# A change to a kernel

A Trainium2 kernel in raw Bass. Each change is traced through the code before it is run; then its result is given, and at the end why.

## The inputs

From the reference program:

~~~python
D_MODEL = 1024
BATCH = 1
SEQ = 256
DEPTH = 1
GRID_W = 64
HEAD_DIM = 64
NA_HEADS = 8
NA_KH_MAX = 8
NA_KW = 16
NA_WIDTH = NA_HEADS * HEAD_DIM
SWA_Q_HEADS = 8
SWA_KV_HEADS = 2
SWA_WINDOW = 128
SWA_BLOCK = 128
SWA_Q_WIDTH = SWA_Q_HEADS * HEAD_DIM
SWA_KV_WIDTH = SWA_KV_HEADS * HEAD_DIM
ROPE_THETA = 500000.0
ROPE_DIM = HEAD_DIM // 4
D_FF = 4 * D_MODEL
IN_WIDTH = 3 * NA_WIDTH + SWA_Q_WIDTH + 2 * SWA_KV_WIDTH + 2 * D_MODEL
IN_SPLITS = [
    NA_WIDTH,
    2 * NA_WIDTH,
    3 * NA_WIDTH,
    3 * NA_WIDTH + SWA_Q_WIDTH,
    3 * NA_WIDTH + SWA_Q_WIDTH + SWA_KV_WIDTH,
    3 * NA_WIDTH + SWA_Q_WIDTH + 2 * SWA_KV_WIDTH,
    3 * NA_WIDTH + SWA_Q_WIDTH + 2 * SWA_KV_WIDTH + D_MODEL,
]
DEEPNORM_ALPHA = (2.0 * DEPTH) ** 0.25
DEEPNORM_BETA = (8.0 * DEPTH) ** -0.25
LN_EPS = 1e-5
MASK_VALUE = -1e30
DEPTH_2 = 2
N_A = DEPTH_2 // 2
N_B = DEPTH_2 - N_A
POOL_WINDOWS = (2, 4, 8, 16)
N_POOL_GROUPS = len(POOL_WINDOWS)
N_KV_HEADS = 4
WINDOW = 128
def setup_inputs(seed=0):
    out = dict(first_inputs(seed))
    for name, value in second_inputs(seed + 1).items():
        if name != "x":
            out[name + "_2"] = value
    return out
def setup_inputs(seed=0):
    import zlib
    import numpy as np
    out = dict(_drawn_inputs(seed))
    spreads = {}
    factors = {'b_in': 6.442,
     'na_rpb': 8.0,
     'swa_sink': 8.0,
     'w_branch_swa': 2.695,
     'b_ff1': 3.956,
     'sinks_2': 3.289,
     'ffn_conv_b_2': 3.724}
    for name, (base, spread) in spreads.items():
        noise = np.random.default_rng([zlib.crc32(name.encode()), seed]).standard_normal(out[name].shape)
        drawn = base * np.exp(spread * noise) if base else spread * noise
        out[name] = __import__('jax').numpy.asarray(drawn.astype(out[name].dtype))
    for name, factor in factors.items():
        out[name] = (out[name] * factor).astype(out[name].dtype)
    return out
~~~

## The kernel

This version passes the check below. Parts that the changes do not touch are left out, as marked.

~~~python
from contextlib import ExitStack
import numpy as np
import concourse.bass as bass
from concourse import mybir
F32 = mybir.dt.float32
F32R = mybir.dt.float32r
BF16 = mybir.dt.bfloat16
I32 = mybir.dt.int32
ALU = mybir.AluOpType
ACT = mybir.ActivationFunctionType
AX_X = mybir.AxisListType.X
P = 128
T = 256
TT = T // P
D = 1024
DC = D // P
HD = 64
# ... lines 18 to 25 left out
ALPHA = float(2.0 ** 0.25)
# ... lines 27 to 30 left out
POOL_WINDOWS = (2, 4, 8, 16)
BAND0 = P + POOL_WINDOWS[-1]
BAND_W = BAND0 + P
UNIT = 2048
UC = UNIT // DC
WIDE = UNIT // 2
RING = 3
U_QKV = 0
U_GATE = U_QKV + 9
U_VALUE = U_QKV + 4
U_BRANCH = U_GATE + 8
U_WOUT = U_BRANCH + 4
U_FF = U_WOUT + 4
PAIRS1 = F1 // (2 * P)
U_POOL = U_FF + 2 * PAIRS1
U_GLU0 = U_POOL + 1
PAIRS2 = F2 // (2 * P)
U_KV = U_GLU0 + 3 * PAIRS2
U_Q = U_KV + 2
U_WO = U_Q + 4
U_GLU1 = U_WO + 4
N_UNITS = U_GLU1 + 3 * PAIRS2
SWAPS = {U_BRANCH + 1: U_BRANCH + 2, U_BRANCH + 2: U_BRANCH + 1, U_FF + 2 * PAIRS1 - 4: U_FF + 2 * PAIRS1 - 3, U_FF + 2 * PAIRS1 - 3: U_FF + 2 * PAIRS1 - 4}
# ... lines 54 to 61 stand in the diff
    if j == PAIRS2 - 1:
        return base + 3 * j - 2, base + 3 * j - 1
# ... lines 64 to 74 left out
def output_tile_units():
    units = list(range(U_QKV, U_BRANCH))
# ... lines 77 to 83 stand in the diff
    return 2 <= j < PAIRS1 - 2
FF_JOINT = PAIRS1 - 4
FF_JOINT_UNITS = [U_FF + 2 * j - 1 for j in range(PAIRS1) if ff_joint(j)]
FF_LAST_UNITS = [U_FF + 2 * PAIRS1 - 5, U_FF + 2 * PAIRS1 - 4]
def reads_before(n):
    if n in FF_JOINT_UNITS:
        return UP_INDEX[n]
    if n in FF_LAST_UNITS:
        return UP_INDEX[FF_LAST_UNITS[0]]
    return max([UP_INDEX[m] + 1 for m in UP_INDEX if m < n and glu_kind(m) == glu_kind(n)], default=0)
GATES_PAUSE = (1, 8)
OUT_MOST = 2
LN1, LN2, MIXPRE0, MIXPOST0, FFNPRE0, FFNPOST0, MIXPRE1, MIXPOST1, FFNPRE1, FFNPOST1 = range(10)
# ... lines 97 to 102 stand in the diff
         (FFNPRE1, BOTH),
         (FFNPOST1, 0), (FFNPOST1, 1)]
ROOT = {root: i for i, root in enumerate(ROOTS)}
HALF = D // 2
# ... lines 107 to 110 left out
X_LN0, X_O1, X_MIXED, X_LN1, X_POOL, X_FFN0, X_KV, X_Q, X_O2, X_FFN1 = range(10)
# ... lines 112 to 125 left out
    at, out = 0, {}
# ... lines 127 to 137 left out
        self.eng, self.sem, self.n, self.offset = eng, sem, 0, 0
    def link(self, ins):
        ins.then_inc(self.sem, 1)
        self.n += 1
        self.eng.wait_ge(self.sem, self.n + self.offset)
# ... lines 143 to 156 left out
class Looped:
    def __init__(self, i, ups, pairs):
        self.i, self.ups, self.pairs = i, ups, pairs
# ... lines 160 to 163 left out
    def up(self, q):
# ... lines 165 to 167 left out
STRAIGHT = Straight()
GLU_ROUNDS = (PAIRS2 - 5) // 2
def build(nc, x, w_stream, params, consts, bands, rpb, positions, out):
    ctx = ExitStack()
    with ctx:
        def sb(name, shape, dt=F32):
            return ctx.enter_context(nc.sbuf_tensor(name, shape, dt))
        def sem(name):
            return ctx.enter_context(nc.semaphore(name))
# ... lines 177 to 180 left out
        x_hi = [x_both[s][:, :, 0, :] for s in range(2)]
        x_lo = [x_both[s][:, :, 1, :] for s in range(2)]
# ... lines 183 to 187 left out
        ident = sb("ident", [P, P])
# ... lines 189 to 191 left out
        neg_sink1 = sb("neg_sink1", [P, HEADS_SWA])
        neg_sink2 = sb("neg_sink2", [P, HEADS_2])
        ident_bf = sb("ident_bf", [P, P], BF16)
# ... lines 195 to 207 stand in the diff
        stat = sb("stat", [P, 11, 8])
        square_sums = sb("square_sums", [P, 10, TT * 4])
        moments6 = sb("moments6", [P, TT, 2 * 6])
# ... lines 211 to 236 left out
        xn_tok = gates[:, 8:16, :].rearrange("p (t c) n -> p t (c n)", t=TT)
        pos_i = probs[0][:, 0:T].bitcast(I32)
# ... lines 239 to 250 stand in the diff
        def hi_of(n):
            return far_hi[n] if n in far_hi else w_hi[n % RING][:, :]
        def lo_of(n):
            return far_lo[n] if n in far_lo else w_lo[n % RING][:, :]
        def wide(w, c):
            return w.rearrange("p (h c n) -> p h c n", h=2, c=4)[:, :, c % 4, :]
# ... lines 257 to 264 stand in the diff
            both = ups[:, (2, 0)[kind]:(2, 0)[kind] + 2, :]
            return both[:, :, 0:T], both[:, :, T:2 * T]
        na_bank = [down[0], down[1], up[2], up[0]]
# ... lines 268 to 274 left out
        w_hi_ready = sem("w_hi_ready")
        w_lo_ready = sem("w_lo_ready")
        unit_done = sem("unit_done")
        up_read = sem("up_read")
        x_hi_ready = sem("x_hi_ready")
        x_ready = sem("x_ready")
# ... lines 281 to 288 left out
        trig_ready = sem("trig_ready")
# ... lines 290 to 318 left out
        rstd_ready = sem("rstd_ready")
        rows_done = sem("rows_done")
        rows_ready = sem("rows_ready")
        band_landed = sem("band_landed")
# ... lines 323 to 328 stand in the diff
        s_ready = sem("s_ready")
# ... lines 330 to 347 left out
        kv_lo_ready = sem("kv_lo_ready")
# ... lines 349 to 361 left out
        def ccol(name, c=0, n=1):
            return con[:, CON[name] + c:CON[name] + c + n]
        def shifted(handle, width, offset):
            return bass.AP(handle[:, :].tensor, offset + P, [[width, P], [-P, 2], [1, T]])
        def pair_view(ap):
            return ap.rearrange("p (t n) -> p t n", t=2)
        def twice(ap):
            return ap.unsqueeze(1).to_broadcast([P, 2, T])
# ... lines 370 to 373 left out
        def hi_ready(fill, c):
            return hi_count[fill] + (c // 2 if fill == X_MIXED else c) + 1
# ... lines 376 to 392 left out
        def _(sp):
# ... lines 394 to 399 left out
            def load_bias(rr):
                at = GRID_ROWS - 3 - rr
                sp.dma_start(bias_na[rr * GRID_W:(rr + 1) * GRID_W, :, :],
# ... lines 403 to 409 stand in the diff
                        sp.dma_start(w32[n % RING][:, :].rearrange("p (h n) -> p h n", h=2),
                                     w_stream[at:at + 2, :, part:part + WIDE].rearrange("h p n -> p h n"))\
# ... lines 412 to 506 left out
                def product(at, j, j0):
                    pool.wait_ge(gelu_ready, at.pair(j + 1))
                    pool.wait_ge(conv_ready, at.pair(j + 1))
                    if j > j0:
                        pool.wait_ge(mid_ready, PAIRS1 + at.pair(j))
                    g.tensor_tensor(glu_m, glu_g, glu_c[1], ALU.mult).then_inc(mid_f32, 1)
# ... lines 513 to 530 left out
        def _(act):
# ... lines 532 to 541 left out
            def next_split(at, n):
                if n + RING < N_UNITS:
                    split(at, n + RING)
# ... lines 545 to 808 left out
            for c in range(DC):
                if c % 4 == 0:
                    act.wait_ge(x_turned, 4 * TURN[FFNPOST0] + c // 2 + 2)
                a.activation(x_hi[X_KV % 2][:, c, P:T], turned_token(c, 1), ACT.Copy, scale=pcol("kv_g", c))\
                    .then_inc(x_hi_ready, 1)
            for t in range(TT):
                for q in range(2):
                    act.wait_ge(x_new, 4 * POST.index(FFNPOST0) + 2 * t + q + 1)
                    mean_square(MIXPRE1, t, q, tok(res, t, q), pre_squared)
            for c in range(DC):
                if c % 4 == 0:
                    act.wait_ge(x_ready, DC * X_KV + c + 4)
                a.activation(pair_view(x_hi[X_Q % 2][:, c, :]), turned_tokens(c), ACT.Copy, scale=pcol("mix_pre1", c))\
                    .then_inc(x_hi_ready, 1)
            spans2 = [(0, P), (P, P + T)]
# ... lines 824 to 832 stand in the diff
                act.wait_ge(pt_done, g - 2)
                for t, (lo, hi) in enumerate(spans2):
                    ins = a.activation(probs[g % 3][:, lo:hi], down[h % 2][:, lo:hi], ACT.Exp,
# ... lines 836 to 838 left out
            def sinks2(p):
# ... lines 840 to 858 stand in the diff
            next_split(STRAIGHT, U_Q + 1)
            for p in range(8):
                probs_out(16 + 2 * p, P + T)
                if p + 1 < 8:
                    exps2(2 * p + 2)
# ... lines 864 to 871 stand in the diff
            for t in range(TT):
                for q in range(2):
                    act.wait_ge(*((wo_done, q + 1) if t == 0 else (unit_done, U_WO + q + 3)))
# ... lines 875 to 879 left out
            act.wait_ge(x_new, 4 * POST.index(FFNPOST1) + 4)
            act.dma_start(out[P:T, HALF + HALF // 2:D], res[:, 1, HALF + HALF // 2:D]).then_inc(out_stored, 16)
        @block.tensor
        def _(pe):
            m = nc.tensor.matmul
            def product(out_ap, w_cols, slot, xh, xl, first, last):
                m(out_ap, w_hi[slot][:, w_cols:w_cols + P], xl, start=first, stop=False, skip_group_check=True)
                m(out_ap, w_hi[slot][:, w_cols:w_cols + P], xh, start=False, stop=False, skip_group_check=True)
                return m(out_ap, w_lo[slot][:, w_cols:w_cols + P], xh, start=False, stop=last, skip_group_check=True)
# ... lines 889 to 892 left out
            def wide_product(out_ap, xh, xl, hi, lo, c):
                m(out_ap, xl, wide(hi, c), start=(c == 0), stop=False, skip_group_check=True)
                m(out_ap, xh, wide(hi, c), start=False, stop=False, skip_group_check=True)
                return m(out_ap, xh, wide(lo, c), start=False, stop=(c == DC - 1), skip_group_check=True)
            def tile(at, n, t, fill, chunks_from=None):
                s = n % RING
                if t == 0:
                    pe.wait_ge(w_lo_ready, at.unit(n + 1))
                    if reads_before(n):
                        pe.wait_ge(up_read, at.up(reads_before(n)))
                for c in range(DC):
                    if chunks_from is not None and t == 0:
                        pe.wait_ge(x_ready, chunks_from + c + 1)
                    ins = product(up[s][:, t * T:(t + 1) * T], c * UC + t * P, s, x_hi[fill % 2][:, c, :],
                                  x_lo[fill % 2][:, c, :], c == 0, c == DC - 1)
                if t == 1:
                    ins.then_inc(unit_done, 1)
            def first_unit(n, fill, low="with", ahead_of_low=None, second_halves=None):
                s = n % RING
                pe.wait_ge(*((w_lo_ready, n + 1) if low == "with" else (w_hi_ready, n + 1)))
                if reads_before(n):
                    pe.wait_ge(up_read, reads_before(n))
                def term(w, x, c, first, last):
                    for t in range(2):
                        ins = m(up[s][:, t * T:(t + 1) * T], w[:, c * UC + t * P:c * UC + (t + 1) * P], x[:, c, :],
                                start=(first and c == 0 and t == 0), stop=(last and c == DC - 1), skip_group_check=True)
                    return ins
                for c in range(DC):
                    if c % 2 == 0 or fill != X_MIXED:
                        pe.wait_ge(x_hi_ready, hi_ready(fill, c))
                    term(hi_of(n), x_hi[fill % 2], c, True, False)
                    if low == "with":
                        term(lo_of(n), x_hi[fill % 2], c, False, False)
                    if second_halves is not None and c == 1:
                        second_halves()
                if low == "second":
                    pe.wait_ge(w_lo_ready, n + 1)
                    for c in range(DC):
                        term(lo_of(n), x_hi[fill % 2], c, False, False)
                for c in range(DC):
                    pe.wait_ge(x_ready, DC * fill + c + 1)
                    ins = term(hi_of(n), x_lo[fill % 2], c, False, low != "last")
                if ahead_of_low is not None:
                    ahead_of_low()
                if low == "last":
                    pe.wait_ge(w_lo_ready, n + 1)
                    for c in range(DC):
                        ins = term(lo_of(n), x_hi[fill % 2], c, False, True)
                ins.then_inc(unit_done, 1)
# ... lines 942 to 1030 left out
            def last_sums_by_bank(n, pairs):
                for t in range(TT):
                    for q in range(2):
                        for k, (slot, ready) in enumerate(pairs):
# ... lines 1035 to 1041 left out
                            if (t, q) == (1, 1):
                                ins.then_inc(unit_done, 1)
                        if (t, q) != (1, 1):
                            ins.then_inc(down_done, 1)
            def sum_unit(at, n, j, slots, first):
                s = n % RING
                pe.wait_ge(w_lo_ready, at.unit(n + 1))
# ... lines 1049 to 1053 left out
                                                slice(c * D + q * HALF, c * D + (q + 1) * HALF), s,
                                                first and c == 0, False)
# ... lines 1056 to 1065 stand in the diff
                for _ in range(count):
                    m(bank[:, 0:P + T], ident_bf[:, :], mask2_bf[:, :], start=True, stop=True, skip_group_check=True)
# ... lines 1068 to 1070 left out
            def turn_half(source, t, q, last, whole=None):
                for c in range(4 * q, 4 * q + 4):
                    if whole is not None and c == 4 * q + 2:
                        pe.wait_ge(*whole)
# ... lines 1075 to 1261 left out
            pe.wait_ge(up_read, U_BRANCH)
# ... lines 1263 to 1266 left out
            def wout_tile(n, t):
                s, (part, q) = n % RING, divmod(n - U_WOUT, 2)
                pe.wait_ge(w_lo_ready, n + 1)
                for c in range(4 * part, 4 * part + 4):
                    pe.wait_ge(x_ready, DC * X_MIXED + c + 1)
# ... lines 1272 to 1277 stand in the diff
            for n in (U_WOUT + 2, U_WOUT + 3):
                wout_tile(n, 0).then_inc(wout_done, 1)
            for n in (U_WOUT + 2, U_WOUT + 3):
# ... lines 1281 to 1287 stand in the diff
                        turn_half(s_tok, t, q, False)
            pe.wait_ge(ln1_part, 1)
# ... lines 1290 to 1367 left out
            def glu(base, fill, k_pre, k_post):
                layer = (U_GLU0, U_GLU1).index(base)
                first_glu_units(base, fill, k_pre, k_post)
                def units(at, j):
# ... lines 1372 to 1389 left out
            def turn_token(t, q):
                pe.wait_ge(x_new, 4 * POST.index(FFNPOST0) + 2 * t + q + 1)
                for c in range(4 * q, 4 * q + 4):
                    ins = nc.tensor.transpose(turned_token(c, t), res[:, t, c * P:(c + 1) * P], ident[:, :])
                    if t and c % 2:
# ... lines 1395 to 1443 stand in the diff
                else:
# ... lines 1445 to 1450 left out
                for half in range(2):
                    m(down[half][:, 0:P + T], ident_bf[:, :], mask2_bf[:, :], start=False, stop=True,
                      skip_group_check=True).then_inc(s_done, 1)
            def attend2(h):
                def v(half, kc):
                    kv = 2 * (h // 8) + half
                    return v_tok2[:, kc, kv * HD:(kv + 1) * HD]
                attend_pair(16 + h, h // 2, X_O2, v, causal_attend)
# ... lines 1459 to 1465 stand in the diff
                if t == 1 and c % 4 == 3:
                    ins.then_inc(unit_done, 1)
# ... lines 1468 to 1470 left out
            OUT_SECOND = {2: (0, 1), 3: (0, 2), 4: (0, 3), 5: (0, 4), 6: (0, 5), 7: (0, 6)}
# ... lines 1472 to 1516 stand in the diff
                for q in range(2):
# ... lines 1518 to 1522 left out
        def _(dve):
            v = nc.vector
            chain = Chain(dve, dve_chain)
            def split(at, n):
                s = n % RING
                dve.wait_ge(w_hi_ready, at.unit(n + 1))
                v.tensor_tensor(lo_of(n), w32[s][:, :], hi_of(n).bitcast(F32), ALU.subtract).then_inc(w_lo_ready, 1)
            def next_split(at, n):
                if n + RING < N_UNITS:
                    split(at, n + RING)
# ... lines 1533 to 1584 left out
            def rotate(r, bank, tiles, count, cos, sin):
                dve.wait_ge(rot_done, r)
                src = bank[:, 0:count * T].rearrange("p (t n) -> p t n", t=count)
                t_ = tmp_rot[r % 2][:, 0:count, :]
                v.tensor_tensor(t_, src, sin.unsqueeze(1).to_broadcast([P, count, T]), ALU.mult).then_inc(rot_read, 1)
                chain.link(v.tensor_tensor(proj[:, tiles:tiles + count, :], proj[:, tiles:tiles + count, :],
                                           cos.unsqueeze(1).to_broadcast([P, count, T]), ALU.mult))
                dve.wait_ge(rot_read, r)
                v.tensor_tensor(proj[:, tiles:tiles + count, :], proj[:, tiles:tiles + count, :], t_, ALU.add)\
                    .then_inc(rot_ready, 1)
# ... lines 1595 to 1600 left out
            for n in range(U_QKV, U_GATE - 1):
# ... lines 1602 to 1606 left out
                if n == U_QKV + 1:
                    dve.wait_ge(vec_turned, 1)
                    v.tensor_copy(vec_rows[:, :], aux[:, 0:P]).then_inc(vec_copied, 1)
                if n == U_QKV + 2:
                    dve.wait_ge(const_ready, 1)
# ... lines 1612 to 1618 stand in the diff
                    rotate(1, down[0], 12, 2, ccol("cos1", 0, T), ccol("sin1", 0, T))
            def scores_out(h, bias, spans, neg_sink, width):
# ... lines 1621 to 1623 left out
                dst, src = scores[h % 2][:, 0:width], down[h % 2][:, 0:width]
                if width == 2 * T:
                    dst, src = pair_view(dst), pair_view(src)
# ... lines 1627 to 1640 left out
            def denominators(h, with_sink):
                dve.wait_ge(p_ready, h + 1)
                src = small[:, 1, 2 * h:2 * h + 2]
                if with_sink:
                    chain.link(v.tensor_tensor(small[:, 3, 2 * h:2 * h + 2], src, small[:, 2, 2 * h:2 * h + 2], ALU.add))
                    src = small[:, 3, 2 * h:2 * h + 2]
# ... lines 1647 to 1696 left out
            def mixed(half):
# ... lines 1698 to 1704 left out
                for gr in range(2 * half, 2 * half + 2):
                    dve.wait_ge(x_hi_ready, hi_count[X_MIXED] + gr + 1)
                    v.scalar_tensor_tensor(out=x_lo[X_MIXED % 2][:, 2 * gr:2 * gr + 2, :],
                                           in0=raw[:, 2 * gr:2 * gr + 2, :], scalar=0.5,
                                           in1=x_hi[X_MIXED % 2][:, 2 * gr:2 * gr + 2, :].bitcast(F32),
                                           op0=ALU.mult, op1=ALU.subtract).then_inc(x_ready, 2)
# ... lines 1711 to 1715 left out
            next_split(STRAIGHT, U_BRANCH + 2)
# ... lines 1717 to 1725 stand in the diff
                    out_, a_, b_ = stat[:, k, 0:TT], sums[:, :, 0], sums[:, :, 1]
                else:
                    out_, a_, b_ = stat[:, k, t:t + 1], sums[:, t, 0:1], sums[:, t, 1:2]
                dve.wait_ge(*count)
                v.scalar_tensor_tensor(out=out_, in0=a_, scalar=RMS_EPS, in1=b_, op0=ALU.add, op1=ALU.add)\
                    .then_inc(var_ready, 1)
            def lower(fills):
                for name, which in fills:
                    for c in range(DC):
                        dve.wait_ge(x_hi_ready, hi_count[which] + (c | 1) + 1)
# ... lines 1736 to 1798 left out
            def scale_pool_weights():
                dve.wait_ge(w_landed[U_POOL % RING], STRAIGHT.landed(U_POOL))
# ... lines 1801 to 1803 left out
                v.tensor_tensor(w, w, gain.to_broadcast([P, len(POOL_WINDOWS), 2, UC]), ALU.mult).then_inc(pool_w_scaled, 1)
            relu_square(STRAIGHT, 0)
# ... lines 1806 to 1811 stand in the diff
                    ff_units(at, j)
            ff_units(STRAIGHT, PAIRS1 - 3)
# ... lines 1814 to 1823 left out
            def scale_later_band():
                dve.wait_ge(rstd_ready, ROOT[MIXPRE0, 1] + 1)
                part = band_parts[:, :, BAND0:BAND_W]
# ... lines 1827 to 1899 left out
            def glu_pair(at, base, layer, j, k_pre):
                first = PAIRS2 * layer
                units = glu_ups(base, j)
                ends = j == PAIRS2 - 1
                for kind in range(2):
                    n = units[kind]
                    upper, u = glu_halves(kind)[0], glu_u[kind][:, :, 2:T + 2]
                    if joint(j):
                        dve.wait_ge(low_copied, FF_JOINT + 2 * at.pair(j) + kind - 1 + layer * JOINT_UNITS)
                        chain.link(v.tensor_tensor(u, upper, pair_view(probs[kind][:, :]), ALU.add))
# ... lines 1910 to 1916 stand in the diff
                        next_split(at, units[kind])
                    dve.wait_ge(conv_first, 2 * at.pair(first + j) + kind + 1)
                    dve.wait_ge(up_read, at.up(UP_INDEX[n] + 1))
# ... lines 1920 to 1960 left out
            for t in range(TT):
                for c in range(DC):
                    dve.wait_ge(*((x_hi_ready, hi_count[X_KV] + (c | 3) + 1) if t else (kv_hi_ready, (c | 3) + 1)))
                    v.scalar_tensor_tensor(out=x_lo[X_KV % 2][:, c, t * P:(t + 1) * P], in0=turned_token(c, t),
                                           scalar=pcol("kv_g", c), in1=x_hi[X_KV % 2][:, c, t * P:(t + 1) * P].bitcast(F32),
                                           op0=ALU.mult, op1=ALU.subtract).then_inc(x_ready if t else kv_lo_ready, 1)
            dve.wait_ge(w_lo_ready, U_GLU0 + 3 * PAIRS2 + 1)
            next_split(STRAIGHT, U_GLU0 + 3 * PAIRS2 - 2)
            variance(MIXPRE1, BOTH, (pre_squared, 4 * PRE.index(MIXPRE1) + 8))
            for c in range(DC):
                dve.wait_ge(x_hi_ready, hi_count[X_Q] + (c | 3) + 1)
                v.scalar_tensor_tensor(out=pair_view(x_lo[X_Q % 2][:, c, :]), in0=turned_tokens(c),
# ... lines 1973 to 1986 stand in the diff
                for t, (lo, hi) in enumerate(((0, P), (P, P + T))):
                    ins = v.tensor_reduce(small[:, 0, 2 * g + t:2 * g + t + 1], down[h % 2][:, lo:hi], AX_X, ALU.max,
                                          negate=True)
                chain.link(ins)
                v.tensor_scalar(small[:, 0, 2 * g:2 * g + 2], small[:, 0, 2 * g:2 * g + 2], SCALE, neg_sink2[:, h:h + 1],
                                ALU.mult, ALU.min).then_inc(negmax_ready, 1)
            def sinks2(p):
                g = 16 + 2 * p
                dve.wait_ge(negmax_ready, g + 2)
                v.tensor_tensor(small[:, 2, 2 * g:2 * g + 4].rearrange("p (h t) -> p h t", h=2),
                                small[:, 0, 2 * g:2 * g + 4].rearrange("p (h t) -> p h t", h=2),
                                pcol("sink2", 2 * p, 2).unsqueeze(2).to_broadcast([P, 2, 2]), ALU.add).then_inc(sink_added, 1)
            def totals(p):
                for h in (2 * p, 2 * p + 1):
                    if h == 2 * p:
# ... lines 2002 to 2008 stand in the diff
            next_split(STRAIGHT, U_Q)
            totals(0)
            for p in range(8):
                if p and p != BETWEEN_MAXIMA:
                    attention_out(X_O2, p - 1)
                if p + 1 < 8:
                    maxima(2 * p + 2)
                    if p == BETWEEN_MAXIMA:
# ... lines 2017 to 2030 stand in the diff
            mix_sums(MIXPOST1, wo_bank, row_b, 1, (row_b_landed, 32))
# ... lines 2032 to 2038 left out
def weight_stream(i):
# ... lines 2040 to 2053 left out
    units = list(columns(w_in))
    swa = i["w_branch_swa"][0][head_columns(SWA_ORDER)]
    for half in range(2):
# ... lines 2057 to 2075 left out
        rows = np.concatenate([i["ffn_conv_w_2"][layer], i["ffn_conv_b_2"][layer][None]])
# ... lines 2077 to 2098 left out
    half = HD // 8
# ... lines 2100 to 2106 left out
    table = {
        "na_mask": masked((ck >= start) & (ck < start + KW)),
        "swa_mask": masked(np.abs(j - p) <= 128),
        "mask2": masked((p - k2 >= 0) & (p - k2 < 128)),
        "cos1": np.cos(ang), "sin1": np.sin(ang) * np.where(d < half, -1.0, 1.0),
        "perm1": eye[partner1].T, "perm2": eye[partner2].T,
# ... lines 2113 to 2124 left out
    first = rpb.shape[1] // 2 - (GRID_ROWS - 1)
# ... lines 2126 to 2146 left out
~~~

## The check

Each version is built for the chip and then run in the instruction-level simulator with its race detector on. The run must end, and the outputs must be finite and agree with the reference within bounds. A version can fail by a data race, a semaphore race, a deadlock, NaN or inf, wrong values, a read of memory that it has not written, or a refusal by the build. The simulator fills memory that was never written with NaN and refuses most reads of bytes that still belong to an earlier tile.

## Change 1, to the kernel above

~~~diff
--- before.py
+++ after.py
@@ -54,8 +54,7 @@
 for _base in (U_GLU0, U_GLU1):
     _at = _base + 3 * (PAIRS2 - 2) + 1
     SWAPS.update({_at: _at + 1, _at + 1: _at + 2, _at + 2: _at})
-SWAPS.update({U_KV: U_KV + 1, U_KV + 1: U_KV})
-STREAM_BREAKS = ((U_BRANCH + 1, U_FF), (U_FF + 2 * PAIRS1 - 4, U_POOL), (U_GLU0 + 3 * PAIRS2 - 5, U_Q), (U_WO, U_GLU1), (U_GLU1 + 3 * PAIRS2 - 5, N_UNITS))
+STREAM_BREAKS = ((U_BRANCH + 1, U_FF), (U_FF + 2 * PAIRS1 - 4, U_POOL), (U_GLU0 + 3 * PAIRS2 - 5, U_GLU1), (U_GLU1 + 3 * PAIRS2 - 5, N_UNITS))
 def stream_unit(n):
     return SWAPS.get(n, n)
 def glu_ups(base, j):
@@ -77,7 +76,6 @@
     units += [U_FF] + [U_FF + 1 + 2 * j for j in range(PAIRS1 - 2)] + [U_FF + 2 * PAIRS1 - 4]
     for base in (U_GLU0, U_GLU1):
         units += [n for j in range(PAIRS2) for n in glu_ups(base, j)]
-    units += list(range(U_KV, U_WO))
     return sorted(units)
 UP_INDEX = {n: q for q, n in enumerate(output_tile_units())}
 def ff_joint(j):
@@ -97,6 +95,7 @@
 S_LN0 = 10
 POST = (MIXPOST0, FFNPOST0, MIXPOST1, FFNPOST1)
 PRE = (FFNPRE0, MIXPRE1, FFNPRE1)
+ROWS = (FFNPRE0, FFNPRE1)
 BOTH = TT
 ROOTS = [(LN1, 0), (LN1, 1), (LN2, 0), (MIXPRE0, 0), (LN2, 1), (MIXPRE0, 1), (MIXPOST0, 0), (MIXPOST0, 1),
          (FFNPRE0, BOTH), (FFNPOST0, 0), (FFNPOST0, 1), (MIXPRE1, BOTH), (MIXPOST1, 0), (MIXPOST1, 1),
@@ -195,13 +194,14 @@
         mask2_bf = sb("mask2_bf", [P, P + T], BF16)
         cos2 = sb("cos2", [P, T])
         sin2 = sb("sin2", [P, T])
+        turns2 = sb("turns2", [P, TT, 2, HD])
         res = sb("res", [P, TT, D])
         proj = sb("proj", [P, 18, T])
         raw = proj[:, 0:DC, :]
         s_tok = proj[:, 0:DC, :].rearrange("p (t c) n -> p t (c n)", t=TT)
         h_feat = proj[:, DC:2 * DC, :]
         pre_junk = [proj[:, c, :].bitcast(BF16) for c in (8, 9, 16, 17)]
-        rows = [sb(f"rows{s}", [P, T]) for s in range(2)]
+        rows = sb("rows", [P, T])
         vec_cols = sb("vec_cols", [P, P])
         vec_rows = sb("vec_rows", [P, P])
         vec_store = nc.dram_tensor("vec_store", (N_VECTORS * D,), F32, kind="Internal").ap()
@@ -239,12 +239,17 @@
         tmp_rot = [gates[:, 12:14, :], gates[:, 14:16, :]]
         angle = [scores[0][:, 0:T], scores[0][:, T:2 * T], scores[1][:, 0:T], scores[1][:, T:2 * T]]
         v_tok2 = v_tok[:, :, 0:4 * HD]
+        rotated = [proj[:, a:a + 2, :] for a in (2, 12, 14, 16, 12)]
         ups = ctx.enter_context(nc.psum_tensor("ups", [P, RING + 1, 2 * T], F32))
         up = [ups[:, b, :] for b in (0, 2, 3)]
         aux = ups[:, 1, :]
         downs = ctx.enter_context(nc.psum_tensor("downs", [P, 4, 2 * T], F32))
         down = [downs[:, b, :] for b in (0, 2, 1, 3)]
-        wo_bank = [[up[U_WO % RING], up[(U_WO + 1) % RING]], [aux, up[(U_WO + 2) % RING]]]
+        kv_bank = [ups[:, 2, :], ups[:, 3, :]]
+        query_bank = [ups[:, 0, :], ups[:, 1, :]]
+        wide_bank = [ups[:, 2, :], ups[:, 3, :]]
+        turned_bank = [down[0], down[1], ups[:, 0, :], ups[:, 1, :], ups[:, 0, :]]
+        wo_bank = [[ups[:, 2, :], ups[:, 1, :]], [ups[:, 3, :], ups[:, 0, :]]]
         far_hi = {U_WO + 2: x_both[X_Q % 2][:, 0:DC // 2, :, :].rearrange("p c s n -> p (c s n)")}
         far_lo = {U_WO + 2: x_both[X_Q % 2][:, DC // 2:DC, :, :].rearrange("p c s n -> p (c s n)")}
         slot_free = {U_WO + 2: U_WO, U_GLU1 + 1: U_WO}
@@ -257,8 +262,6 @@
         diff = [*up, aux]
         value_bank = [up[U_VALUE % RING], up[(U_VALUE + 1) % RING]]
         wout_bank = [[down[0], down[1]], [up[2], up[0]]]
-        def row_bank(k):
-            return aux if k == MIXPRE1 else down[0]
         def glu_bank(kind, t):
             return ups[:, (2, 0)[kind] + t, :]
         def glu_halves(kind):
@@ -323,6 +326,14 @@
         rot_done = sem("rot_done")
         rot_read = sem("rot_read")
         rot_ready = sem("rot_ready")
+        sin_signed = sem("sin_signed")
+        tables_turned = sem("tables_turned")
+        v2_ready = sem("v2_ready")
+        wide_done = sem("wide_done")
+        qk_read = sem("qk_read")
+        qk_rotated = sem("qk_rotated")
+        qk_turned = sem("qk_turned")
+        qk_ready = sem("qk_ready")
         v_turned = sem("v_turned")
         v_ready = sem("v_ready")
         s_done = sem("s_done")
@@ -403,7 +414,7 @@
                              rpb[:, :, at * GRID_W:(at + BIAS_ROWS) * GRID_W]).then_inc(bias_landed, 16)
             def load_unit(n):
                 sp.wait_ge(w_lo_ready, n - RING + 1)
-                for first, count in ((U_VALUE, 2), (U_WOUT, 4), (U_WO, 4)):
+                for first, count in ((U_VALUE, 2), (U_WOUT, 4), (U_KV, 2), (U_Q + 2, 2), (U_WO, 4)):
                     if first <= n < first + count:
                         tiles = count // 2
                         at, part = first + (n - first) % tiles * 2, (n - first) // tiles * WIDE
@@ -824,9 +835,9 @@
             ACT_SPLITS = {0: U_Q + 2, 2: U_Q + 3, 4: U_WO, 5: U_WO + 1, 6: U_WO + 2}
             def sink2(h):
                 return pcol("sink2", h)
-            def projected(n, tiles):
-                act.wait_ge(unit_done, n + 1)
-                a.activation(proj[:, tiles:tiles + 2, :], pair_view(up[n % RING][:, :]), ACT.Copy).then_inc(up_read, 1)
+            def turned_copy(i, tiles):
+                act.wait_ge(qk_turned, i + 1)
+                a.activation(proj[:, tiles:tiles + 2, :], pair_view(turned_bank[i][:, :]), ACT.Copy).then_inc(qk_ready, 1)
             def exps2(h):
                 g = 16 + h
                 act.wait_ge(negmax_ready, g + 1)
@@ -840,19 +851,18 @@
                 g = 16 + 2 * p
                 act.wait_ge(sink_added, p + 1)
                 a.activation(small[:, 2, 2 * g:2 * g + 4], small[:, 2, 2 * g:2 * g + 4], ACT.Exp).then_inc(sink_ready, 1)
-            act.wait_ge(unit_done, U_KV + 1)
-            act.wait_ge(rstd_ready, ROOT[MIXPRE1, BOTH] + 1)
-            for kc in range(TT):
-                ins = a.activation(v_tok2[:, kc, :], up[U_KV % RING][:, kc * UC:(kc + 1) * UC], ACT.Copy,
-                                   scale=stat[:, MIXPRE1, 2 + kc:3 + kc])
-            ins.then_inc(up_read, 1)
             next_split(STRAIGHT, U_KV - 1)
             next_split(STRAIGHT, U_KV)
-            projected(U_KV + 1, 0)
             next_split(STRAIGHT, U_KV + 1)
-            projected(U_Q, 4)
+            act.wait_ge(rstd_ready, ROOT[MIXPRE1, BOTH] + 1)
+            act.wait_ge(qk_read, 1)
+            for kc in range(TT):
+                ins = a.activation(v_tok2[:, kc, :], kv_bank[kc][:, UC:2 * UC], ACT.Copy,
+                                   scale=stat[:, MIXPRE1, 2 + kc:3 + kc])
+            ins.then_inc(v2_ready, 1)
+            turned_copy(0, 0)
             next_split(STRAIGHT, U_Q)
-            projected(U_Q + 1, 6)
+            turned_copy(1, 4)
             exps2(0)
             exps2(1)
             sinks2(0)
@@ -864,8 +874,11 @@
                     exps2(2 * p + 3)
                     sinks2(p + 1)
                 probs_out(16 + 2 * p + 1, P + T)
-                if p < 2:
-                    projected(U_Q + 2 + p, 8 + 2 * p)
+                if p == 0:
+                    turned_copy(2, 6)
+                if p == 2:
+                    turned_copy(3, 8)
+                    turned_copy(4, 10)
                 if p in ACT_SPLITS:
                     next_split(STRAIGHT, ACT_SPLITS[p])
                 attention_out(16 + 2 * p + 1, X_O2, p)
@@ -1056,10 +1069,10 @@
                 ins.then_inc(unit_done, 1)
             def spread(k):
                 pe.wait_ge(rstd_ready, ROOT[k, BOTH] + 1)
-                if PRE.index(k):
-                    pe.wait_ge(rows_ready, PRE.index(k))
+                if ROWS.index(k):
+                    pe.wait_ge(rows_ready, ROWS.index(k))
                 for t in range(TT):
-                    ins = m(row_bank(k)[:, t * P:(t + 1) * P], stat[:, k, 2 + t:3 + t].to_broadcast([P, P]), ident[:, :],
+                    ins = m(down[0][:, t * P:(t + 1) * P], stat[:, k, 2 + t:3 + t].to_broadcast([P, P]), ident[:, :],
                             start=True, stop=True, skip_group_check=True)
                 ins.then_inc(rows_done, 1)
             def keep_busy(bank, count):
@@ -1272,6 +1285,14 @@
                     ins = wide_product(wout_bank[t][q][:, :], xm_hi[:, c, t * P:(t + 1) * P], xm_lo[:, c, t * P:(t + 1) * P],
                                        w_hi[s][:, :], w_lo[s][:, :], c)
                 return ins
+            def turn_tables():
+                pe.wait_ge(trig_ready, 2)
+                pe.wait_ge(sin_signed, 1)
+                for t in range(TT):
+                    for k, table in enumerate((cos2, sin2)):
+                        at = (2 * t + k) * P
+                        ins = nc.tensor.transpose(aux[:, at:at + P], table[:, t * P:(t + 1) * P], ident[:, :])
+                ins.then_inc(tables_turned, 1)
             for n in (U_WOUT, U_WOUT + 1):
                 wout_tile(n, 0)
                 wout_tile(n, 1).then_inc(unit_done, 1)
@@ -1281,7 +1302,8 @@
                 wout_tile(n, 1).then_inc(unit_done, 1)
             for t in range(TT):
                 if t:
-                    keep_busy(up[1], 11)
+                    turn_tables()
+                    keep_busy(up[1], 8)
                 else:
                     for q in range(2):
                         pe.wait_ge(ln1_ready, q + 1)
@@ -1395,49 +1417,92 @@
                         ins.then_inc(x_turned, 1)
                 if t == 0:
                     ins.then_inc(kv_turned, 1)
-            def value_term(t, c, x, w):
-                return m(up[U_KV % RING][:, t * UC:(t + 1) * UC], x[X_KV % 2][:, c, t * P:(t + 1) * P],
-                         w[:, c * UC:(c + 1) * UC], start=(t == 0 and c == 0 and x is x_hi and w is v_hi),
-                         stop=(c == DC - 1 and x is x_lo), skip_group_check=True)
-            v_hi, v_lo = hi_of(U_KV), lo_of(U_KV)
+            def kv_term(t, c, x, w, start=False, stop=False):
+                return m(kv_bank[t][:, :], x[X_KV % 2][:, c, t * P:(t + 1) * P], wide(w(U_KV + c // 4), c), start=start,
+                         stop=stop, skip_group_check=True)
+            def kv_upper(t, c):
+                if c == 4:
+                    pe.wait_ge(w_hi_ready, U_KV + 2)
+                kv_term(t, c, x_hi, hi_of, start=(c == 0))
+                if c < 4:
+                    kv_term(t, c, x_hi, lo_of)
             turn_token(0, 0)
             turn_token(0, 1)
             pe.wait_ge(w_lo_ready, U_KV + 1)
-            pe.wait_ge(up_read, reads_before(U_KV))
+            pe.wait_ge(up_read, UP_INDEX[U_GLU1])
             for c in range(DC):
                 pe.wait_ge(kv_hi_ready, c + 1)
-                value_term(0, c, x_hi, v_hi)
-                value_term(0, c, x_hi, v_lo)
+                kv_upper(0, c)
             turn_token(1, 0)
             turn_token(1, 1)
             for c in range(DC):
                 pe.wait_ge(x_hi_ready, hi_ready(X_KV, c))
-                value_term(1, c, x_hi, v_hi)
-                value_term(1, c, x_hi, v_lo)
+                kv_upper(1, c)
+            for part in range(2):
+                for t in range(TT):
+                    for c in range(4 * part, 4 * part + 4):
+                        pe.wait_ge(*((x_ready, DC * X_KV + c + 1) if t else (kv_lo_ready, c + 1)))
+                        ins = kv_term(t, c, x_lo, hi_of)
+                if part == 0:
+                    ins.then_inc(unit_done, 1)
+            pe.wait_ge(w_lo_ready, U_KV + 2)
+            for t in range(TT):
+                for c in range(4, DC):
+                    ins = kv_term(t, c, x_hi, lo_of, stop=(c == DC - 1))
+            ins.then_inc(unit_done, 1)
+            def turn_rotated(i):
+                pe.wait_ge(qk_rotated, i + 1)
+                for f in range(2):
+                    for t in range(TT):
+                        ins = nc.tensor.transpose(turned_bank[i][:, f * T + t * P:f * T + (t + 1) * P],
+                                                  rotated[i][:, t, f * P:(f + 1) * P], ident[:, :])
+                ins.then_inc(qk_turned, 1)
+            def turn_rotated_wide(t):
+                pe.wait_ge(qk_rotated, 4 + t)
+                if t == 0:
+                    pe.wait_ge(qk_ready, 3)
+                whole = rotated[3 + t].rearrange("p a n -> p (a n)")
+                for f in range(4):
+                    ins = nc.tensor.transpose(turned_bank[3 + f // 2][:, f % 2 * T + t * P:f % 2 * T + (t + 1) * P],
+                                              whole[:, f * P:(f + 1) * P], ident[:, :])
+                    if t and f % 2:
+                        ins.then_inc(qk_turned, 1)
+            def query_term(n, t, c, x, w, start=False, stop=False):
+                return m(query_bank[n - U_Q][:, t * UC:(t + 1) * UC], x[X_Q % 2][:, c, t * P:(t + 1) * P],
+                         w(n)[:, c * UC:(c + 1) * UC], start=start, stop=stop, skip_group_check=True)
+            def query_tile(n, t):
+                if t == 0:
+                    pe.wait_ge(w_lo_ready, n + 1)
+                for c in range(DC):
+                    query_term(n, t, c, x_lo, hi_of, start=(t == 0 and c == 0))
+                    query_term(n, t, c, x_hi, hi_of)
+                    ins = query_term(n, t, c, x_hi, lo_of, stop=(c == DC - 1))
+                if t == 1:
+                    ins.then_inc(unit_done, 1)
+            pe.wait_ge(w_hi_ready, U_Q + 1)
             for c in range(DC):
-                pe.wait_ge(kv_lo_ready, c + 1)
-                value_term(0, c, x_lo, v_hi)
+                pe.wait_ge(x_hi_ready, hi_ready(X_Q, c))
+                for t in range(TT):
+                    query_term(U_Q, t, c, x_hi, hi_of, start=(t == 0 and c == 0))
             for c in range(DC):
-                pe.wait_ge(x_ready, DC * X_KV + c + 1)
-                ins = value_term(1, c, x_lo, v_hi)
+                pe.wait_ge(x_ready, DC * X_Q + c + 1)
+                for t in range(TT):
+                    query_term(U_Q, t, c, x_lo, hi_of)
+            turn_rotated(0)
+            pe.wait_ge(w_lo_ready, U_Q + 1)
+            for c in range(DC):
+                for t in range(TT):
+                    ins = query_term(U_Q, t, c, x_hi, lo_of, stop=(c == DC - 1))
             ins.then_inc(unit_done, 1)
-            def partners(n, first_tile):
-                pe.wait_ge(up_read, UP_INDEX[n] + 1)
-                for t in range(2):
-                    ins = m(up[n % RING][:, t * T:(t + 1) * T], ccol("perm2", 0, P), proj[:, first_tile + t, :],
-                            start=(t == 0), stop=True, skip_group_check=True)
-                ins.then_inc(rot_done, 1)
-            first_unit(U_KV + 1, X_KV, "last", lambda: spread(MIXPRE1))
-            first_unit(U_Q, X_Q, "last", lambda: partners(U_KV + 1, 0))
-            tile(STRAIGHT, U_Q + 1, 0, X_Q)
-            partners(U_Q, 4)
-            tile(STRAIGHT, U_Q + 1, 1, X_Q)
+            query_tile(U_Q + 1, 0)
+            turn_rotated(1)
+            query_tile(U_Q + 1, 1)
             causal = [(0, 0, P), (P, 1, T)]
             causal_turn = [(0, 0), (P, P), (2 * P, 2 * P)]
             causal_attend = [(0, 0, T, 0), (1, T, P, P)]
             def score2(h):
                 if h % 4 == 0:
-                    pe.wait_ge(rot_ready, 3 + 2 + h // 4)
+                    pe.wait_ge(qk_ready, 2 + h // 4)
                 if h == 0:
                     pe.wait_ge(x_new, 4 * POST.index(FFNPOST0) + 4)
                     pe.wait_ge(mask_ready, 1)
@@ -1459,7 +1524,7 @@
             def out_chunk(q, c, t):
                 n = U_WO + c // 4 * 2 + q
                 pe.wait_ge(w_lo_ready, n + 1)
-                pe.wait_ge(rot_read, (6, 8)[q])
+                pe.wait_ge(*((qk_ready, 5) if q else (qk_read, 5)))
                 pe.wait_ge(x_ready, DC * X_O2 + c + 1)
                 ins = wide_product(wo_bank[t][q][:, :], x_hi[X_O2 % 2][:, c, t * P:(t + 1) * P],
                                    x_lo[X_O2 % 2][:, c, t * P:(t + 1) * P], hi_of(n), lo_of(n), c)
@@ -1472,45 +1537,43 @@
             def out_pair(q, c):
                 for t in range(TT):
                     out_chunk(q, c, t)
-            def query_half(t, half):
-                n = U_Q + 3
-                s = n % RING
-                if t == 0 and half == 0:
-                    pe.wait_ge(w_lo_ready, n + 1)
-                    pe.wait_ge(up_read, reads_before(n))
-                for c in range(4 * half, 4 * half + 4):
-                    ins = product(up[s][:, t * T:(t + 1) * T], c * UC + t * P, s, x_hi[X_Q % 2][:, c, :],
-                                  x_lo[X_Q % 2][:, c, :], c == 0, c == DC - 1)
-                if t == 1 and half == 1:
+            def wide_queries(t, first, last):
+                n = U_Q + 2 + first // 4
+                pe.wait_ge(w_lo_ready, n + 1)
+                for c in range(first, last):
+                    ins = wide_product(wide_bank[t][:, :], x_hi[X_Q % 2][:, c, t * P:(t + 1) * P],
+                                       x_lo[X_Q % 2][:, c, t * P:(t + 1) * P], hi_of(n), lo_of(n), c)
+                if t == 1 and last % 4 == 0:
                     ins.then_inc(unit_done, 1)
+                elif last == DC:
+                    ins.then_inc(wide_done, 1)
             score2(0)
-            pe.wait_ge(rot_read, 4)
-            tile(STRAIGHT, U_Q + 2, 0, X_Q)
-            partners(U_Q + 1, 6)
+            pe.wait_ge(qk_read, 1)
+            pe.wait_ge(v2_ready, 1)
+            wide_queries(0, 0, 4)
             for p in range(8):
                 if p + 1 < 8:
                     score2(2 * p + 2)
                 if p == 0:
-                    tile(STRAIGHT, U_Q + 2, 1, X_Q)
-                    pe.wait_ge(up_read, UP_INDEX[U_KV] + 1)
-                if p == 1:
-                    partners(U_Q + 2, 8)
+                    wide_queries(1, 0, 4)
                 if p == 2:
-                    partners(U_Q + 3, 10)
+                    turn_rotated_wide(0)
                 if p == 3:
                     out_pair(1, 0)
                 turn(16 + 2 * p, causal_turn)
-                if p == 0:
-                    pe.wait_ge(rot_read, 5)
                 if p < 2:
-                    query_half(p, 0)
+                    wide_queries(p, 4, 6)
                 else:
                     out_pair(*OUT_FIRST[p])
                 turn(16 + 2 * p + 1, causal_turn)
+                if p == 0:
+                    turn_rotated(2)
                 if p < 2:
-                    query_half(p, 1)
+                    wide_queries(p, 6, 8)
                 else:
                     out_pair(*OUT_SECOND[p])
+                if p == 2:
+                    turn_rotated_wide(1)
                 attend2(2 * p)
             out_pair(1, DC - 2)
             for t in range(TT):
@@ -1612,7 +1675,7 @@
                     v.tensor_copy(ident_bf[:, :], ident[:, :])
                     v.tensor_copy(mask2_bf[:, :], ccol("mask2", 0, P + T)).then_inc(mask_ready, 1)
                     dve.wait_ge(trig_ready, 2)
-                    chain.link(v.tensor_scalar(sin2[:, :], sin2[:, :], ccol("sign2"), None, ALU.mult))
+                    v.tensor_scalar(sin2[:, :], sin2[:, :], ccol("sign2"), None, ALU.mult).then_inc(sin_signed, 1)
                 if n in (U_QKV + 4, U_QKV + 5):
                     first_base(n - U_QKV - 4)
                 if n == U_QKV + 6:
@@ -1717,9 +1780,9 @@
             mixed(1)
             next_split(STRAIGHT, U_BRANCH + 3)
             def rows_out(k):
-                dve.wait_ge(rows_done, PRE.index(k) + 1)
-                v.tensor_copy(rows[k % 2][:, 0:T], row_bank(k)[:, 0:T]).then_inc(rows_ready, 1)
-                dve.wait_ge(rows_ready, PRE.index(k) + 1)
+                dve.wait_ge(rows_done, ROWS.index(k) + 1)
+                v.tensor_copy(rows[:, 0:T], down[0][:, 0:T]).then_inc(rows_ready, 1)
+                dve.wait_ge(rows_ready, ROWS.index(k) + 1)
             def variance(k, t, count):
                 sums = sums_of(k)
                 if t == BOTH:
@@ -1806,6 +1869,8 @@
             next_split(STRAIGHT, U_FF)
             for j in range(1, 4):
                 ff_units(STRAIGHT, j)
+            dve.wait_ge(tables_turned, 1)
+            chain.link(v.tensor_copy(turns2[:, :, :, :], aux.rearrange("p (t k n) -> p t k n", t=TT, k=2)[:, :, :, 0:HD]))
             with dve.Fori(0, (PAIRS1 - 7) // 3) as i:
                 at = Looped(i, 3, 3)
                 for j in range(4, 7):
@@ -1910,7 +1975,7 @@
                         upper = u
                     else:
                         dve.wait_ge(unit_done, at.unit(n + 1))
-                    v.tensor_tensor(u, upper, twice(rows[k_pre % 2][:, 0:T]), ALU.mult).then_inc(up_read, 1)
+                    v.tensor_tensor(u, upper, twice(rows[:, 0:T]), ALU.mult).then_inc(up_read, 1)
                     if n == base:
                         next_split(at, n - 1)
                     if not (ends and kind):
@@ -1973,14 +2038,38 @@
                                        scalar=pcol("mix_pre1", c), in1=pair_view(x_hi[X_Q % 2][:, c, :]).bitcast(F32),
                                        op0=ALU.mult, op1=ALU.subtract).then_inc(x_ready, 1)
             next_split(STRAIGHT, U_GLU0 + 3 * PAIRS2 - 1)
+            dve.wait_ge(rstd_ready, ROOT[MIXPRE1, BOTH] + 1)
+            for t in range(TT):
+                ins = v.tensor_scalar(turns2[:, t, :, :], turns2[:, t, :, :], stat[:, MIXPRE1, 2 + t:3 + t], None, ALU.mult)
+            chain.link(ins)
+            def turn_table(t0, tiles, k, heads, first, last):
+                return turns2[:, t0:t0 + tiles, k, first:last].unsqueeze(2).to_broadcast([P, tiles, heads, last - first])
+            def rotate_tokens(i, src, t0, tiles, heads):
+                def by_head(ap):
+                    return ap.rearrange("p t (h d) -> p t h d", d=HD)
+                half = HD // 2
+                shape = dict(t=tiles)
+                flat = tmp_rot[i % 2].rearrange("p a n -> p (a n)").rearrange("p (t n) -> p t n", **shape)
+                dst = rotated[i].rearrange("p a n -> p (a n)").rearrange("p (t n) -> p t n", **shape)
+                for first in (0, half):
+                    v.tensor_tensor(by_head(flat)[:, :, :, first:first + half],
+                                    by_head(src)[:, :, :, half - first:HD - first],
+                                    turn_table(t0, tiles, 1, heads, first, first + half), ALU.mult)
+                v.tensor_tensor(by_head(dst), by_head(src), turn_table(t0, tiles, 0, heads, 0, HD), ALU.mult)\
+                    .then_inc(qk_read, 1)
+                dve.wait_ge(qk_read, i + 1)
+                v.tensor_tensor(dst, dst, flat, ALU.add).then_inc(qk_rotated, 1)
+            def rotate_query(i):
+                dve.wait_ge(unit_done, U_Q + i)
+                rotate_tokens(i, pair_view(query_bank[i - 1][:, :]), 0, TT, 4)
+            def rotate_wide(t):
+                dve.wait_ge(*((unit_done, U_Q + 4) if t else (wide_done, 1)))
+                rotate_tokens(3 + t, wide_bank[t][:, :].unsqueeze(1), t, 1, 8)
+            dve.wait_ge(unit_done, U_KV + 2)
+            rotate_tokens(0, ups[:, 2:4, 0:UC], 0, TT, 4)
             next_split(STRAIGHT, U_KV)
-            rows_out(MIXPRE1)
-            for table in (cos2, sin2):
-                ins = v.tensor_tensor(table[:, :], table[:, :], rows[MIXPRE1 % 2][:, 0:T], ALU.mult)
-            chain.link(ins)
-            rotate(4, up[(U_KV + 1) % RING], 0, 2, cos2[:, :], sin2[:, :])
+            rotate_query(1)
             next_split(STRAIGHT, U_KV + 1)
-            rotate(5, up[U_Q % RING], 4, 2, cos2[:, :], sin2[:, :])
             def maxima(h):
                 g = 16 + h
                 dve.wait_ge(s_done, g + 1)
@@ -2002,7 +2091,7 @@
                         dve.wait_ge(sink_ready, p + 1)
                     denominators(16 + h, True)
             BETWEEN_MAXIMA = 5
-            DVE_SPLITS = {0: U_Q + 1, 1: U_Q + 2, 3: U_Q + 3, 5: U_WO}
+            DVE_SPLITS = {1: U_Q + 1, 2: U_Q + 2, 3: U_Q + 3, 5: U_WO}
             maxima(0)
             maxima(1)
             sinks2(0)
@@ -2017,14 +2106,14 @@
                         attention_out(X_O2, p - 1)
                     maxima(2 * p + 3)
                     sinks2(p + 1)
-                if p in (0, 2):
-                    rotate(6 + p, up[(U_Q + 1 + p) % RING], 6 + 2 * p, 2, cos2[:, :], sin2[:, :])
+                if p == 0:
+                    rotate_query(2)
                 if p in DVE_SPLITS:
                     next_split(STRAIGHT, DVE_SPLITS[p])
                 if p + 1 < 8:
                     totals(p + 1)
-                if p == 1:
-                    rotate(6 + p, up[(U_Q + 1 + p) % RING], 6 + 2 * p, 2, cos2[:, :], sin2[:, :])
+                if p < 2:
+                    rotate_wide(p)
             dve.wait_ge(pn_ready, 32)
             next_split(STRAIGHT, U_WO + 1)
             attention_out(X_O2, 7)
~~~

### Trace

1. The hunks, in order.
- `SWAPS` and `STREAM_BREAKS` lose the KV swap and one break.
- `output_tile_units` drops `U_KV..U_WO-1`, so `UP_INDEX` and the `up_read` counts shrink.
- `ROWS` replaces `PRE` for `rows_done` and `rows_ready`; `rows` becomes one buffer; `turns2` is new.
- New views: `rotated` in `proj`; `kv_bank`, `query_bank`, `wide_bank`, `turned_bank`, `wo_bank` in PSUM. `row_bank` goes.
- Eight new semaphores.
- `load_unit` loads `U_KV` and `U_Q + 2` in the wide form.
- ACT: `turned_copy` replaces `projected`; the `v_tok2` copy moves.
- PE: `spread`, `turn_tables`, `kv_term`, `query_term`, `turn_rotated`, `wide_queries`, new waits in `score2` and `out_chunk`.
- DVE: `sin_signed`, `rows_out`, the `turns2` copy and scaling, `rotate_tokens`, shifted `DVE_SPLITS`.

2. Banks. `up = ups` 0, 2, 3 and `aux = ups` 1. `kv_bank` and `wide_bank` are `ups` 2, 3; `query_bank` is `ups` 0, 1; `turned_bank` is `down[0]`, `down[1]`, `ups` 0, 1, 0. But `turn_rotated_wide` writes `turned_bank[3 + f // 2]`, which is `ups` 1 and 0.

3. Tables. `turn_tables` waits `trig_ready` 2 and `sin_signed` 1, then writes four 128-column blocks, exactly 512 columns of `aux`. DVE waits `tables_turned` 1 and fills all of `turns2` through `chain.link`. The scaling waits `rstd_ready` and is linked before `rotate_tokens` reads it. Any other users of `aux` between `turn_tables` and the copy would be in lines left out.

4. KV banks. PE waits `up_read` at `UP_INDEX[U_GLU1]`, the count of all reads up to the end of the first GLU. The second `unit_done` gives `U_KV + 2`. DVE waits for that value, reads `ups[:, 2:4, 0:UC]` three times and puts `qk_read` 1 on the third. ACT reads `kv_bank[kc][:, UC:2 * UC]` after `act.wait_ge(qk_read, 1)`, so the two readers never overlap. PE overwrites these banks only after `qk_read` 1 and `v2_ready` 1. Closed.

5. Layout. `wide` views a unit as h=2, c=4, n=256. The load takes units `U_KV`, `U_KV + 1` (tiles=1) at part 0 or 1024, so h=0 is the first stream unit. With the swap removed, the copy that was values at `U_KV` now sits second, matching keys at `0:UC` and values at `UC:2 * UC`. `kv_upper` starts each bank at c=0; all three terms cover c=0..7.

6. Query banks. `query_term(U_Q, ...)` writes `ups` 0 with one `start` at t=0, c=0; t=1 has disjoint columns, the idiom that the Trainium skill's page "PSUM — Partial Sum Buffer" allows. `rotate_query(1)` waits `unit_done` `U_Q + 1`, `rotate_query(2)` waits `U_Q + 2`. `turn_rotated(2)` writes `ups` 0 after `qk_rotated` 3, which follows `qk_read` 2. `turn_rotated_wide(0)` waits `qk_rotated` 4 and `qk_ready` 3, covering DVE's read of `ups` 1 and ACT's read of `ups` 0.

7. `down[0]`, `down[1]`. `turn_rotated(0)` and `(1)` write them; `score2(0)` waits `qk_ready` 2 before writing both. The definition of `turned_token` is left out, so its banks are not judged.

8. `rotated[1]` and `rotated[4]` are both `proj[12:14]`. `rotate_wide(1)` waits `unit_done` `U_Q + 4`, raised by a matmul after the transposes of `turn_rotated(1)`; matmuls complete in program order. `tmp_rot[i % 2]` reuse: rotation i+2 rewrites what the add of rotation i read, and `dve.wait_ge(qk_read, i + 2)` of rotation i+1 waits on an instruction behind that add. Same-queue write after read, low risk.

9. `unit_done` order on PE: `U_Q + 3` at `wide_queries(1, 0, 4)`, `wide_done` at `(0, 6, 8)`, `U_Q + 4` at `(1, 6, 8)`. `(1, 4, 6)` raises nothing. Counts agree with the DVE waits.

10. Can the splits deadlock? The ACT `split` body is left out; for ring reuse `next_split(n)` prepares unit n+3 in the slot of n. On DVE, `split` waits `w_hi_ready` n+1. PE needs `w_lo_ready` `U_Q + 1` after `turn_rotated(0)`; DVE's `next_split(U_GLU0 + 3 * PAIRS2 - 1)` equals `next_split(U_KV - 1)`, splits `U_KV + 2 = U_Q`, and comes before rotation 0. ACT's `next_split(U_KV - 1)`, `(U_KV)`, `(U_KV + 1)` come first and at most need `unit_done` `U_KV + 2`. DVE `next_split(U_KV)` gives `U_Q + 1` before `rotate_query(1)`; `next_split(U_KV + 1)` gives `U_Q + 2` for `wide_queries(0, 0, 4)`.

11. Unit `U_Q + 3`: ACT `next_split(U_Q)` precedes `turned_copy(1, 4)`; DVE `next_split(U_Q)` precedes `totals(0)`. PE needs it at p=0. No cycle.

12. ACT p=0, with `ACT_SPLITS` unchanged: `turned_copy(2, 6)` waits `qk_turned` 3. PE raises it at p=0 after `turn(17)` and `qk_rotated` 3. DVE runs `rotate_query(2)` at p=0 after `maxima(2)`, `maxima(3)`, which need `score2(2)`, issued first in PE's p=0. `probs_out(17)` comes before the copy. ACT then splits in the slot of `U_Q + 2`, needing `U_Q + 3`, raised early in PE's p=0. `score2(4)` at PE p=1 waits `qk_ready` 3, raised here.

13. DVE p=0 ends with `rotate_wide(0)`, waiting `wide_done` from PE p=0, before `attend2(0)`. DVE p=1 ends with `rotate_wide(1)`, waiting `U_Q + 4` after `turn(18)`, `turn(19)`; `totals(1)` was done at DVE p=0. PE p=2 runs `score2(6)`, `turn_rotated_wide(0)`, `turn(20)`, `out_pair(*OUT_FIRST[2])`. `OUT_SECOND[2]` is q=0; `OUT_FIRST` is left out. A q=0 chunk waits `qk_read` 5 (DVE p=1) and `w_lo_ready` `U_WO + 1`, from `DVE_SPLITS[1]`, which splits `U_Q + 4 = U_WO`. ACT split that unit by `next_split(U_Q + 1)` before the loop. A q=1 chunk here would deadlock on `qk_ready` 5; `out_pair(1, 0)` at p=3 marks the first q=1 chunk.

14. `wo_bank[t][0]` is `ups` 2, 3, read last by rotations 3 and 4, closed by `qk_read` 5. `wo_bank[t][1]` is `ups` 1, 0, closed by `qk_ready` 5. ACT p=2 waits `qk_turned` 4 and 5, raised at t=1, f=1 and f=3. `turned_copy(3, 8)` reads `ups` 1 while PE still writes only `ups` 0. `score2(8)` at p=3 waits `qk_ready` 4, `score2(12)` waits 5. Unit `U_WO + 1` is needed at p=3: ACT splits it at p=0, DVE at p=2, after `rotate_wide(1)`.

15. `proj[12:18]` overlaps `h_feat` and `pre_junk` (16, 17). ACT's `mean_square` of `MIXPRE1` precedes `pre_squared` and the root that DVE waits on before any rotation. Head order: wide h=0 is `U_Q + 2`, giving tiles 8, 9, and h=1 tiles 10, 11, as before. The rotation swaps halves of 32 with the signed sine per feature; `partner2` and `sign2` are left out.

16. Operands: each DVE product in `rotate_tokens` has one PSUM input and a four-dimensional pattern; PSUM writes are matmuls and fp32 transposes. SBUF grows 1 KiB for `turns2` and loses 1 KiB of `rows`. The semaphore total cannot be formed.

17. Weighing. No printed line shows an unordered access or a cycle. The riskiest new access is ACT's read of the KV banks with no `unit_done` wait of its own, beside DVE's read and ahead of PE's overwrite; `act.wait_ge(qk_read, 1)` and `pe.wait_ge(v2_ready, 1)` close it. Among the open points are `aux` after `turn_tables` and the banks of `turned_token`. The forecast is a pass.

Verdict before the run: it passes the check (chance of passing: 66 in 100).

### Result

The version passed the check. It also gave the right result on a Trainium2 chip.

## Why change 1 passed

A near version failed with a data race:

~~~text
PsumBankConflict: PSUM bank conflict (core 0): DVE READ(ups) and the earlier Activation READ(ups) both use PSUM bank 2, partitions 0-31, and nothing orders them: the earlier instruction is Activation instruction #413 and engine DVE is only synchronized with Activation instructions through #411.
Prior Instruction I-1452 : ACT Activation wait:S[rstd_ready]>=12 out=[dt.float32@v_tok_set:[[1024, 128], [1, 256]]] in=[dt.float32@ups_set+1280:[[2048, 128], [1, 256]], 0, dt.float32@stat_set+50:[[88, 128], [1, 1]], 0] func=ActivationFunctionType.Copy 
[cut]
~~~

From that version to this one:

~~~diff
--- before.py
+++ after.py
@@ -854,11 +854,11 @@
             next_split(STRAIGHT, U_KV - 1)
             next_split(STRAIGHT, U_KV)
-            act.wait_ge(unit_done, U_KV + 2)
+            next_split(STRAIGHT, U_KV + 1)
             act.wait_ge(rstd_ready, ROOT[MIXPRE1, BOTH] + 1)
+            act.wait_ge(qk_read, 1)
             for kc in range(TT):
                 ins = a.activation(v_tok2[:, kc, :], kv_bank[kc][:, UC:2 * UC], ACT.Copy,
                                    scale=stat[:, MIXPRE1, 2 + kc:3 + kc])
             ins.then_inc(v2_ready, 1)
-            next_split(STRAIGHT, U_KV + 1)
             turned_copy(0, 0)
             next_split(STRAIGHT, U_Q)
~~~

The most fragile place is the pair of KV banks. After this change keys and values share them: `kv_bank = [ups[:, 2, :], ups[:, 3, :]]`, keys in `0:UC` for DVE's `rotate_tokens(0, ups[:, 2:4, 0:UC], 0, TT, 4)`, values in `UC:2 * UC` for ACT's copy into `v_tok2`.

The rule comes from the Trainium skill's page "PSUM — Partial Sum Buffer": two engines may not touch one bank and quadrant at once, even when both only read and the columns are disjoint. The message agrees with it.

In the near version ACT waited on `act.wait_ge(unit_done, U_KV + 2)`, the same value DVE waits on. That orders both readers behind PE but not against each other. The prior instruction I-1452 is the copy for `kc` = 0: it writes `v_tok_set`, waits on `rstd_ready`, and reads `ups_set+1280`, which is 2 × 512 + 256, bank 2 from column 256. The DVE side is not printed; it is likely the first product of rotation 0.

`act.wait_ge(qk_read, 1)` closes this. `qk_read` is raised by the third and last PSUM read of that rotation, which itself follows `unit_done` at `U_KV + 2`. PE reuses the banks only after `qk_read` 1 and `v2_ready` 1. The move of `next_split(STRAIGHT, U_KV + 1)` alone is not run.

The trace in hindsight. Step 4 decided it: it found ACT and DVE reading the same KV banks and closed the overlap with `act.wait_ge(qk_read, 1)`, the line the near version lacked.

Steps 10 to 12 rested on the left-out ACT `split` body, step 13 on a guess about `OUT_FIRST`, step 5 on the left-out weight order, and step 15 on left-out `sign2`, `partner2` and root code. The pass settles, for the simulator's check, the open points on `aux` after `turn_tables`, the banks of `turned_token`, `OUT_FIRST` and the semaphore total. The chip run confirms the output values, the wide layout and rotation included.

To carry over. When a change puts two results into one PSUM bank and quadrant for ScalarE and VectorE to read, check that one reader is ordered behind the other's last read of that bank, here by a wait on a semaphore raised by that read. A shared wait on the matmul's completion, or disjoint columns, does not keep them apart.
